# A change to a kernel

A Trainium2 kernel in raw Bass. Each change is traced through the code before it is run; then its result is given, and at the end why.

## The inputs

From the reference program:

~~~python
D_MODEL = 1024
BATCH = 1
SEQ = 1024
DEPTH = 1
HEAD_DIM = 64
BLOCK_Q = 128
NORM_EPS = 1e-6
NEG_INF = -1e30
ATTN_SCALE = HEAD_DIM ** -0.5
SWA_HEADS = 4
SWA_KV_HEADS = 2
SWA_GROUP = SWA_HEADS // SWA_KV_HEADS
SWA_WINDOW = 128
FOX_HEADS = 4
SB_HEADS = 4
DSA_HEADS = 4
IDX_HEADS = 4
IDX_DIM = 64
IDX_SCALE = IDX_DIM ** -0.5
DSA_TOPK_MAX = 256
T5_BUCKETS = 32
T5_MAX_DISTANCE = 128
T5_HEADS = SWA_HEADS + DSA_HEADS
N_BRANCHES = 4
BRANCH_WIDTH = 4 * HEAD_DIM
N_GROUPS = 4
EXPERTS_PER_GROUP = 8
N_EXPERTS = N_GROUPS * EXPERTS_PER_GROUP
EXPERT_FF = 512
TOP_K_IN_GROUP = 2
MOE_BLOCK = 128
IN_COLS = sum(IN_SPLITS)
kernel_name = 'hybrid_gated_swa_fox_stickbreak_dsa_hmoe'
_drawn_inputs = setup_inputs
def setup_inputs(seed: int = 0) -> dict:
    key = jax.random.key(seed)
    ks = jax.random.split(key, 17)
    f32 = jnp.float32
    nrm = lambda k, shp: jax.random.normal(k, shp, f32)
    return {
        'x': nrm(ks[0], (BATCH, SEQ, D_MODEL)),
        'norm_mix_g': 1.0 + 0.02 * nrm(ks[1], (DEPTH, D_MODEL)),
        'w_in': nrm(ks[2], (DEPTH, D_MODEL, IN_COLS)) * D_MODEL ** -0.5,
        'forget_bias': jax.random.uniform(ks[3], (DEPTH, FOX_HEADS), f32, 1.0, 5.0),
        'attn_sinks': 0.5 * nrm(ks[4], (DEPTH, SWA_HEADS)),
        'qk_gain': 1.0 + 0.02 * nrm(ks[5], (DEPTH, 3, 2, HEAD_DIM)),
        'w_branch': nrm(ks[6], (DEPTH, N_BRANCHES, BRANCH_WIDTH, D_MODEL)) * BRANCH_WIDTH ** -0.5,
        'w_out': nrm(ks[7], (DEPTH, D_MODEL, D_MODEL)) * D_MODEL ** -0.5,
        't5_table': 0.5 * nrm(ks[8], (T5_BUCKETS, T5_HEADS)),
        'norm_ffn_g': 1.0 + 0.02 * nrm(ks[9], (DEPTH, D_MODEL)),
        'w_router_group': nrm(ks[10], (DEPTH, D_MODEL, N_GROUPS)) * D_MODEL ** -0.5,
        'b_router_group': 0.01 * nrm(ks[11], (DEPTH, N_GROUPS)),
        'w_router_expert': nrm(ks[12], (DEPTH, D_MODEL, N_EXPERTS)) * D_MODEL ** -0.5,
        'b_router_expert': 0.01 * nrm(ks[13], (DEPTH, N_EXPERTS)),
        'w_expert_up': nrm(ks[14], (DEPTH, N_EXPERTS, D_MODEL, 2 * EXPERT_FF)) * D_MODEL ** -0.5,
        'w_expert_down': nrm(ks[15], (DEPTH, N_EXPERTS, EXPERT_FF, D_MODEL)) * EXPERT_FF ** -0.5,
    }
def setup_inputs(seed=0):
    import zlib
    import numpy as np
    out = dict(_drawn_inputs(seed))
    spreads = {}
    factors = {'attn_sinks': 200.0, 'qk_gain': 4.021, 'b_router_group': 10.437, 'b_router_expert': 3.004}
    for name, (base, spread) in spreads.items():
        noise = np.random.default_rng([zlib.crc32(name.encode()), seed]).standard_normal(out[name].shape)
        drawn = base * np.exp(spread * noise) if base else spread * noise
        out[name] = jnp.asarray(drawn.astype(out[name].dtype))
    for name, factor in factors.items():
        out[name] = (out[name] * factor).astype(out[name].dtype)
    return out
~~~

## The kernel

This version passes the check below. Parts that the changes do not touch are left out, as marked.

~~~python
from contextlib import ExitStack, contextmanager
import numpy as np
import concourse.bass as bass
from concourse import mybir
ALU = mybir.AluOpType
ACT = mybir.ActivationFunctionType
AX = mybir.AxisListType.X
F32 = mybir.dt.float32
FR = mybir.dt.float32r
BF16 = mybir.dt.bfloat16
I32 = mybir.dt.int32
U32 = mybir.dt.uint32
P = 128
D = 1024
T = 1024
KC = D // P
NT = T // P
HALF = 512
HD = 64
NH = 4
# ... lines 21 to 32 left out
BAND = 2 * P
# ... lines 34 to 37 left out
GROUPS, PER_GROUP, EXPERTS, FF = 4, 8, 32, 512
MAX_BLOCKS = 48
SLOTS = (MAX_BLOCKS + 4) * P
PAIR, RING, RAW = 2, 4, 12
UP_PAIRS, DOWN_PAIRS = KC // PAIR, FF // P // PAIR
PAIRS = UP_PAIRS + DOWN_PAIRS
# ... lines 44 to 47 left out
    def sem(name):
        made.append(nc.alloc_semaphore(name))
        return made[-1]
# ... lines 51 to 60 left out
def align_right(nc, c, name, size):
    gap = (nc.sbuf_top - size - PHASE) % LINE
    if gap:
        c.enter_context(nc.sbuf_tensor(name, [P, gap // 4], F32, side="right"))
def multiply(pe, out, lhs, rhs, after_first=None):
    for k, ((a_hi, a_lo), (b_hi, b_lo)) in enumerate(zip(lhs, rhs)):
# ... lines 67 to 69 left out
        if k == 0 and after_first is not None:
# ... lines 71 to 76 left out
def build(nc, a, out):
# ... lines 78 to 85 left out
    h2d = dram("h2d", (T, D))
    slots = dram("slots", (SLOTS, 2), I32)
    with ExitStack() as top:
        ident = top.enter_context(nc.sbuf_tensor("ident", [P, P], F32))
        lg = top.enter_context(nc.sbuf_tensor("lg", [P, NT, 36], F32))
        sem = top.enter_context(semaphores(nc))
        ring = WeightRing(nc, sem, next_address(nc))
        landed = [[sem(f"{name}_stored{s}") for s in range(2)] for name in ("x2", "h2")]
        g_stored = [sem(f"gates_stored{s}") for s in range(2)]
        with ExitStack() as joint:
            with ExitStack() as mem:
# ... lines 97 to 110 left out
                mix(nc, a, joint_sem, block, logged, ident, lg, slots_qk, selm, sel_at, oh_at, oh, ol, qkh, qkl, vtok, crow,
                    gatesT, out, h2d, landed, ring, g_stored)
            ring.add_parts(nc, top)
            eblk = top.enter_context(nc.sbuf_tensor("eblk", [1, MAX_BLOCKS + 2], I32))
            pairs = top.enter_context(nc.sbuf_tensor("pairs", [1, 1], I32))
            route_and_experts(nc, a, joint_sem, block, logged, ident, lg, eblk, pairs, slots, h2d, out, ring, landed)
class GateStream:
    def __init__(self, nc, c, sem):
        sb = lambda n, s, d=F32: c.enter_context(nc.sbuf_tensor(n, s, d))
        self.raw = [sb(f"gs_raw{s}", [P, KC * P]) for s in range(3)]
# ... lines 121 to 125 left out
        self.w_loaded = [sem(f"gs_w_loaded{s}") for s in range(3)]
        self.stored = sem("gs_stored")
        self.w_high = sem("gs_w_high")
        self.w_low = sem("gs_w_low")
V_ROWS = 3
V_PIECES = 4 + -(-KC // V_ROWS)
GATE_PIECE = V_PIECES + QK_CHUNKS
# ... lines 133 to 136 left out
def project(nc, a, ident, hT, stream, selm, sel_at, qkh, qkl, vtok):
# ... lines 138 to 141 left out
    with ExitStack() as c:
        sb = lambda n, s, d=F32: c.enter_context(nc.sbuf_tensor(n, s, d))
        sem = c.enter_context(semaphores(nc))
        raw, wh, wl = stream.raw, stream.wh, stream.wl
        w_loaded, w_high, w_low = stream.w_loaded, stream.w_high, stream.w_low
        xt = [sb(f"pj_x{s}", [P, D]) for s in range(3)]
        g = sb("pj_g", [P, D])
# ... lines 149 to 157 left out
        over_vh = lambda name, n, cols, d=F32: nc.alloc_sbuf_tensor_at(name, [P, cols], d, offset=vh_at + n * HALF * 4)
# ... lines 159 to 220 left out
        def parts_of(p):
            if p >= V_PIECES:
                c = p - V_PIECES
                return flat(wh[c % 2][:, :, :]), flat(wl[c % 2][:, :, :]), raw[p % 3][:, :]
            if p < 4:
                return flat(vh[:, 2 * p:2 * p + 2, :]), flat(vl[:, 2 * p:2 * p + 2, :]), raw[p % 3][:, 0:2 * V0]
            j = (p - 4) * V_ROWS
            n = min(V_ROWS, KC - j)
            return vh1[:, j:j + n, :], vl1[:, j:j + n, :], raw[p % 3][:, 0:n * V1].rearrange("p (k n) -> p k n", k=n)
        @block.sync
        def _(sp):
# ... lines 232 to 235 left out
            def load(p):
                if p >= 3:
                    sp.wait_ge(w_low, p - 2)
                if p < 4:
                    src, n = a["w_v0"][p], 2 * V0
                elif p < V_PIECES:
                    j = (p - 4) * V_ROWS
                    n = min(V_ROWS, KC - j) * V1
                    src = a["w_v1"][:, j * V1:j * V1 + n]
                elif p < GATE_PIECE:
                    src, n = a["w_qk"][p - V_PIECES], KC * P
                else:
                    src, n = a["w_gate"][p - GATE_PIECE], KC * P
                sp.dma_start(raw[p % 3][:, 0:n], src).then_inc(w_loaded[p % 3], 16)
            def store_v(n):
                half, t = divmod(n, NT)
                sp.wait_ge(v_evacuated, v_evacuations(n))
                f, w = (n_ // HD * (HD + 1) for n_ in ((0, V_SIDE[0]) if half == 0 else V_SIDE))
# ... lines 254 to 259 left out
            sp.dma_start(g[:, :], a["norm_mix_g"].to_broadcast([P, D])).then_inc(g_loaded, 16)
# ... lines 261 to 281 left out
            for k in range(QK_CHUNKS):
# ... lines 283 to 285 left out
                if k == IDX_Q + 1:
                    sp.wait_ge(stored, 32 * (IDX_Q + 2))
                    sp.wait_ge(v_multiplied, 2 * NT)
                    for part, qk in enumerate((qkh, qkl)):
                        rows = slice(part * HD, (part + 1) * HD)
                        sp.dma_start(iq[rows, :, :].bitcast(F32), qk[IDX_Q * P:(IDX_Q + 2) * P, :].rearrange(
                            "(h d) t -> d h t", d=HD)).then_inc(idx_loaded, 16)
                        for half in range(2):
                            sp.dma_start(ik[half * HD:(half + 1) * HD, part, :].bitcast(F32),
# ... lines 295 to 298 left out
        def _(pool):
# ... lines 300 to 313 left out
            def low(p):
                pool.wait_ge(w_high, p + 1)
                hi, lo, src = parts_of(p)
                pool.tensor_tensor(lo, src, hi.bitcast(F32), ALU.subtract).then_inc(w_low, 1)
# ... lines 318 to 320 left out
        def _(act):
            act.preload_act_table_set("natural_log_exp_and_others")
            def root(t):
# ... lines 324 to 326 left out
                act.activation(ls[:, t:t + 1], ss[:, t:t + 1], ACT.Ln, scale=1.0 / D, bias=EPS).then_inc(x_act, 1)
# ... lines 328 to 332 left out
            def high(p):
                act.wait_ge(w_loaded[p % 3], 16 * (p // 3 + 1))
                if p >= V_PIECES + 2:
                    act.wait_ge(multiplied[1], p - V_PIECES - 1)
                hi, _, src = parts_of(p)
                act.activation(hi, src, ACT.Copy).then_inc(w_high, 1)
# ... lines 339 to 421 left out
        def _(dve):
# ... lines 423 to 445 left out
            def evacuate(k, h):
                cols = slice(h * HALF, (h + 1) * HALF)
# ... lines 448 to 450 left out
                if k == DSA_K:
                    dve.wait_ge(inverted, h + 1)
                    normal, plain = slice(0, HD), slice(HD, P)
# ... lines 454 to 519 left out
            assert rounds[0] == EARLY_ROUNDS, rounds
            dve.wait_ge(picked, 2 + 4 * EARLY_ROUNDS)
        @block.tensor
        def _(pe):
# ... lines 524 to 557 left out
            def half(k, h, between={}):
                pe.wait_ge(w_low, V_PIECES + k + 1)
# ... lines 560 to 563 left out
                cols = slice(h * HALF, (h + 1) * HALF)
# ... lines 565 to 573 left out
            def v_tile(n, halves, w, between={}):
                rows = slice(n % NT * P, (n % NT + 1) * P)
# ... lines 576 to 579 left out
                for q in range(KC):
                    if n == 0 and q % 2 == 0:
                        pe.wait_ge(w_low, q // 2 + 1)
                    pe.matmul(bank[:, 0:w], hT[0][:, q, rows], halves[0][:, q, :], start=(q == 0), stop=False)
                    pe.matmul(bank[:, 0:w], hT[0][:, q, rows], halves[1][:, q, :], start=False, stop=False)
                    last = pe.matmul(bank[:, 0:w], hT[1][:, q, rows], halves[0][:, q, :], start=False, stop=(q == KC - 1))
# ... lines 586 to 594 left out
            pe.wait_ge(w_low, V_PIECES)
            for n in range(NT, 2 * NT):
                v_tile(n, (vh1, vl1), V1)
            half(0, 0)
            half(0, 1, {3: turn_fg})
            half(1, 0, {6: lambda: means(0, 0)})
            half(1, 1, {1: lambda: means(0, 1)})
            for k in range(2, QK_CHUNKS):
# ... lines 603 to 610 left out
                for h in range(2):
                    half(k, h, hooks[h])
            pe.wait_ge(w_low, GATE_PIECE + 1)
            pe.wait_ge(rectified, len(UNITS))
            side = QK_CHUNKS % 2
            for h in range(2):
                cols = slice(h * HALF, (h + 1) * HALF)
                multiply(pe, si[:, cols], [(wh[side][:, q, :], wl[side][:, q, :]) for q in range(KC)],
                         [(hT[0][:, q, cols], hT[1][:, q, cols]) for q in range(KC)])
def select_and_gate(nc, a, hT, stream, slots, selm, sel_at, qkh, qkl, gatesT, crow, t5line, g_stored):
    with ExitStack() as c:
        sb = lambda n, s, d=F32: c.enter_context(nc.sbuf_tensor(n, s, d))
        sem = c.enter_context(semaphores(nc))
# ... lines 624 to 638 left out
        raw, wh, wl = stream.raw, stream.wh, stream.wl
        w_loaded, w_high, w_low = stream.w_loaded, stream.w_high, stream.w_low
# ... lines 641 to 663 left out
        place = lambda k: (GATE_PIECE + k) % 3
# ... lines 665 to 667 left out
        def _(sp):
            def load(k):
                sp.wait_ge(w_low, GATE_PIECE + k - 2)
                sp.dma_start(raw[place(k)][:, :], a["w_gate"][k]).then_inc(w_loaded[place(k)], 16)
# ... lines 672 to 694 left out
        def _(pool):
# ... lines 696 to 702 left out
            def low(k):
                pool.wait_ge(w_high, GATE_PIECE + k + 1)
                w2 = wh[side(k)][:, :, :].rearrange("p k n -> p (k n)")
                pool.tensor_tensor(wl[side(k)][:, :, :].rearrange("p k n -> p (k n)"), raw[place(k)][:, :],
                                   w2.bitcast(F32), ALU.subtract).then_inc(w_low, 1)
# ... lines 708 to 713 left out
            for v in range(2):
                for h in range(NH):
                    src = bass.AP(t5line.tensor, (v * NH + h) * T5_LINE, [[1, P], [1, BAND]])
                    pool.dma_start(reversed_[:, v * NH + h, :], src).then_inc(reversed_loaded, 16)
# ... lines 718 to 728 left out
            pool.wait_ge(w_low, GATE_PIECE + 9)
# ... lines 730 to 745 left out
        def _(act):
# ... lines 747 to 752 left out
            def high(k):
                act.wait_ge(w_loaded[place(k)], raw_count(k))
                act.wait_ge(gated, k * 2 - 2)
                act.activation(wh[side(k)][:, :, :], raw[place(k)][:, :].rearrange("p (k n) -> p k n", k=KC),
# ... lines 757 to 770 left out
        def _(dve):
# ... lines 772 to 793 left out
            for number, pair in enumerate(PICK_PAIRS):
                pick_rounds = TOPK // 8
                accs = [selm[:, sel_at[i]:sel_at[i] + i + 1, :].rearrange("p b k -> p (b k)") for i in pair]
                if number == 0:
                    pick_rounds -= EARLY_ROUNDS
                    dve.sem_inc(picked, 2)
# ... lines 800 to 804 left out
                with dve.Fori(0, pick_rounds) as rnd:
                    for j, acc in enumerate(accs):
                        dve.wait_ge(picked, rnd * 4 + n - 1 + j)
                        dve.sem_inc(wait_carrier, 1)
                        dve.max(top8[j][:, :], acc).then_inc(picked, 1)
                    for j, acc in enumerate(accs):
                        dve.wait_ge(picked, rnd * 4 + n + 1 + j)
                        dve.sem_inc(wait_carrier, 1)
# ... lines 813 to 818 left out
                if number == 1:
# ... lines 820 to 825 left out
                    for h in range(NH):
                        half = slice(h % 2 * BAND, (h % 2 + 1) * BAND)
                        dve.tensor_scalar(slots.t5[:, NH + h, :], tp[2 + h // 2][:, half], slots.far[:, h:h + 1], None,
# ... lines 829 to 834 left out
        def _(pe):
            pe.sem_inc(gated, 2)
            for k in range(NG):
                pe.wait_ge(w_low, GATE_PIECE + k + 1)
                for h in range(2):
# ... lines 840 to 843 left out
                    cols = slice(h * HALF, (h + 1) * HALF)
# ... lines 845 to 861 left out
        self.sem, self.n = sem, 0
# ... lines 863 to 913 left out
def load_head(sp, slots, H, qkh, qkl, crow):
# ... lines 915 to 919 left out
    for half in range(2):
        rows = slice(half * HD, (half + 1) * HD)
        sp.dma_start(slots.q[s][rows, :].bitcast(F32), q[half]).then_inc(slots.loaded[s], 16)
        sp.dma_start(slots.kh[s][rows, :].bitcast(F32), k[0]).then_inc(slots.loaded[s], 16)
        if kind != "fox":
            sp.dma_start(slots.kl[s][rows, :].bitcast(F32), k[1]).then_inc(slots.loaded[s], 16)
# ... lines 926 to 933 left out
def mix(nc, a, sem, block, logged, ident, lg, slots, selm, sel_at, oh_at, oh, ol, qkh, qkl, vtok, crow, gatesT, out, h2d, landed, ring, gates_stored):
# ... lines 935 to 938 left out
    def add_o_group(u, w):
        H, i = ATT_UNITS[w]
        order = TILES[HEADS[H][0]]
        if H % 2 == 1 and all(later // 4 != i // 4 for later in order[order.index(i) + 1:]):
# ... lines 943 to 959 left out
    with ExitStack() as c:
        sb = lambda n, s, d=F32: c.enter_context(nc.sbuf_tensor(n, s, d))
        slots.add(nc, c, (2, 3))
        over = lambda n, s, at, d=F32: nc.alloc_sbuf_tensor_at(n, s, d, offset=at)
# ... lines 964 to 1004 left out
        class Split:
            def __init__(self, name, high_at, low_at):
                self.raw = over(f"{name}_raw", [P, T], low_at)
# ... lines 1008 to 1017 left out
        in_oh = lambda name, n: over(name, [P, D], oh_at + n * ROW)
# ... lines 1019 to 1025 left out
        assert ring.raw_at[IN_ROUTE[1]] + 2 * ROW <= oh_at
        assert oh_at + 11 * ROW <= ring.raw_at[IN_ROUTE[2]] and ring.raw_at[IN_ROUTE[3]] + 2 * ROW <= oh_at + 2 * KC * ROW
# ... lines 1028 to 1092 left out
        def o_parts(g):
            pair, half, _ = groups[g][2]
            H = 2 * pair
            chunk = 2 * branch[HEADS[H][0]] + HEADS[H][1] // 2
            return [part_[:, chunk, half * HALF:(half + 1) * HALF] for part_ in (oh, ol, o_raw)]
        last_of = lambda kind: (KINDS.index(kind) + 1) * PER_KIND - 1
        @block.sync
        def _(sp):
            def load_v(kind):
                first, last = v_head(kind, 0) * (HD + 1), (v_head(kind, NH - 1) + 1) * (HD + 1)
                place, h = v_place[kind]
                at = h * (HD + 1)
                sp.dma_start(place[:, :, at:at + last - first], vtok[:, first:last].rearrange("(b p) d -> p b d", p=P)).then_inc(v_loaded[kind], 16)
            def load_wb(k):
                sp.dma_start(wb[k % 2].raw[:, :], a["w_br"][k]).then_inc(wb_loaded[k % 2], 16)
# ... lines 1108 to 1110 left out
            def load_wo(k):
                sp.dma_start(wo[k].raw[:, :], a["w_out"][:, k, :]).then_inc(wo_loaded[k], 16)
# ... lines 1113 to 1145 left out
                load_gate(n)
                if j == 1 and k + 1 <= 5:
                    load_wo(k + 1)
            sp.wait_ge(multiplied, NP - NB)
            load_wo(6)
            sp.wait_ge(multiplied, NP)
            load_wo(7)
            sp.dma_start(gcol[:, :], a["ffn_gain_cols"]).then_inc(small_loaded, 16)
            sp.dma_start(br[:, :], a["b_router"].to_broadcast([P, 36])).then_inc(small_loaded, 16)
            load_x(0)
            load_x(1)
            sp.dma_start(wr[:, :, :], a["w_router"]).then_inc(small_loaded, 16)
            sp.dma_start(g[:, :], a["norm_ffn_g"].to_broadcast([P, D])).then_inc(small_loaded, 16)
            for tile in range(NT):
                s = tile % 2
                sp.wait_ge(x2_made, tile + 1 + (tile == LAST))
                if tile + 2 < NT:
# ... lines 1163 to 1174 stand in the diff
                pool.memset(keep[s][:, T:T + 1], 1.0).then_inc(made, 1)
            pool.wait_ge(made, 2)
            for stored in gates_stored:
                pool.wait_ge(stored, 16 * NP // 2)
            slots.zero(pool, (2, 3))
            pool.wait_ge(slots.zeroed, 8)
            for n in o_group.values():
                after_group(pool, copied, n)
                hi, lo, raw = o_parts(n)
                pool.tensor_tensor(lo, raw, hi.bitcast(F32), ALU.subtract).then_inc(o_low, 1)
            for k in range(2, KC):
                pool.wait_ge(multiplied, NB * (k - 1))
                pool.dma_start(wb[k % 2].raw[:, :], a["w_br"][k]).then_inc(wb_late[k % 2], 16)
        @block.scalar
        def _(act):
            def soften(u):
# ... lines 1191 to 1214 left out
            def copy_turned(g, u):
# ... lines 1216 to 1218 left out
                if b is None:
                    hi, _, raw = o_parts(g)
                    act.activation(hi, flat(t_ps[g % 2]), ACT.Copy)
                    act.activation(raw, flat(t_ps[g % 2]), ACT.Copy).then_inc(done, 1)
# ... lines 1223 to 1226 left out
            def wb_hi(k):
# ... lines 1228 to 1231 left out
                act.activation(wb[k % 2].high[:, :], wb[k % 2].raw[:, :], ACT.Copy).then_inc(wb_high, 1)
            def wo_hi(k):
                act.wait_ge(wo_loaded[k], 16)
                act.activation(wo[k].high[:, :], wo[k].raw[:, :], ACT.Copy).then_inc(wo_high, 1)
# ... lines 1236 to 1276 left out
            for tile in range(LAST):
                square(tile, slice(0, D), ss[:, tile:tile + 1], tile + 1)
                act.wait_ge(squared, tile + 1)
                invert(tile, ss[:, tile:tile + 1], 1.0 / D, EPS)
                copy(tile, 0, KC, tile + 1)
            square(LAST, slice(0, HALF), ss[:, LAST:LAST + 1], NT)
            copy(LAST, 0, KC // 2, NT)
            square(LAST, slice(HALF, D), ss[:, NT:NT + 1], NT + 1)
            act.wait_ge(squared, NT + 1)
            act.wait_ge(half_mean, 1)
            invert(LAST, ss[:, NT:NT + 1], 1.0 / D, ss[:, LAST:LAST + 1])
            copy(LAST, KC // 2, KC, NT + 1)
        @block.vector
        def _(dve):
# ... lines 1291 to 1337 left out
            def finish(u):
# ... lines 1339 to 1342 left out
                place = o[:, i, H % 2 * HD:(H % 2 + 1) * HD]
# ... lines 1344 to 1350 left out
                dve.tensor_scalar(place, O[:, 0:HD], rden[u % 2][:, 0:1], None, ALU.mult).then_inc(done, 1)
            def low_part(pair):
                return dve.tensor_tensor(pair.low[:, :], pair.raw[:, :], pair.high[:, :].bitcast(F32), ALU.subtract)
# ... lines 1354 to 1432 left out
            for tile in range(LAST):
                if tile:
                    log(tile - 1)
                add_x(tile, slice(0, D), tile + 1)
# ... lines 1437 to 1440 left out
            add_x(LAST, slice(0, HALF), NT)
            dve.wait_ge(squared, NT)
            dve.tensor_scalar(ss[:, LAST:LAST + 1], ss[:, LAST:LAST + 1], 1.0 / D, EPS, ALU.mult, ALU.add).then_inc(half_mean, 1)
            add_x(LAST, slice(HALF, D), NT + 1)
# ... lines 1445 to 1447 left out
        def _(pe):
# ... lines 1449 to 1481 left out
            def turn_o(g):
                u, _, (pair, half, w) = groups[g]
                after(pe, finished, w)
                after_group(pe, copied, g - 2)
                for j in range(4):
                    last = pe.transpose(t_ps[g % 2][:, j, :], place_of(2 * pair)[:, half * 4 + j, :], ident[:, :])
# ... lines 1488 to 1512 left out
            def branch_product(n):
# ... lines 1514 to 1524 left out
                for h in range(2):
                    cols = slice(h * HALF, (h + 1) * HALF)
# ... lines 1527 to 1534 left out
            def partial(tile, k, h, first, final):
                s = tile % 2
                cols = slice(h * HALF, (h + 1) * HALF)
# ... lines 1538 to 1582 left out
            pe.wait_ge(x2_made, LAST - 1)
            for h in range(2):
                for k in range(KC):
                    last = partial(LAST, k, h, k == 0, k == KC - 1)
                    if k == KC - 1:
                        last.then_inc(projected, 1)
                    if h == 0 and k == 3:
                        turn_x2(LAST - 1, 0, KC, LAST)
                    if h == 1 and k == 1:
                        route(LAST - 1, 0, KC, LAST)
                    if h == 1 and k == 5:
                        turn_x2(LAST, 0, KC // 2, NT)
            turn_x2(LAST, KC // 2, KC, NT + 1)
            route(LAST, 0, KC // 2, NT)
            route(LAST, KC // 2, KC, NT + 1)
class WeightRing:
    ORDER = (2, 3, 0, 1, 6, 7, 8, 9, 4, 5, 10, 11)
# ... lines 1600 to 1608 stand in the diff
    def add_parts(self, nc, c):
        sb = lambda n, s, d=F32: c.enter_context(nc.sbuf_tensor(n, s, d))
        assert next_address(nc) == self.base
        sb("ex_raw_place", [P, (self.end - self.base) // 4])
        self.wh = [sb(f"ex_wh{r}", [P, PAIR, D], FR) for r in range(RING)]
# ... lines 1614 to 1623 stand in the diff
    dve.tensor_tensor(ring.wl[r][:, :, :], ring.raw[slot][:, :, :], ring.wh[r][:, :, :].bitcast(F32),
                      ALU.subtract).then_inc(ring.w_low, 1)
def route_and_experts(nc, a, sem, block, logged, ident, lg, eblk, pairs, slots, h2d, out, ring, landed):
    with ExitStack() as c:
        sb = lambda n, s, d=F32: c.enter_context(nc.sbuf_tensor(n, s, d))
        E8 = [P, NT, PER_GROUP]
        rank4 = sb("rt_rank4", [P, GROUPS])
        rank8 = sb("rt_rank8", [P, PER_GROUP])
        gs = sb("rt_gs", [P, NT, GROUPS])
        goh = sb("rt_goh", [P, NT, GROUPS])
        m0 = sb("rt_m0", [P, NT, 1])
        m1 = sb("rt_m1", [P, NT, 1])
        m2 = sb("rt_m2", [P, NT, 1])
        peak = sb("rt_peak", [P, NT, 1])
        gsum = sb("rt_gsum", [P, NT, 1])
        pg = sb("rt_pg", [P, NT, 1])
        ein = sb("rt_ein", E8)
# ... lines 1641 to 1645 left out
        full = sb("rt_full", [P, 2, NT, EXPERTS], BF16)
        ones = sb("rt_ones", [P, P], BF16)
        before = sb("rt_before", [P, P], BF16)
        steps = sb("rt_steps", [P, NT])
        count = sb("rt_count", [P, EXPERTS])
        nblk = sb("rt_nblk", [P, EXPERTS])
        bend = sb("rt_bend", [P, EXPERTS])
        base = sb("rt_base", [P, EXPERTS])
# ... lines 1654 to 1663 left out
        stride = sb("rt_stride", [P, EXPERTS])
        own = sb("rt_own", [P, 1])
        first = sb("rt_first", [P, EXPERTS])
        to_end = sb("rt_to_end", [P, EXPERTS])
        bcmp = sb("rt_bcmp", [P, EXPERTS])
        ebcol = sb("rt_ebcol", [P, 1])
        half = sb("rt_half", [1, 1])
# ... lines 1671 to 1674 left out
        wh, wl = ring.wh, ring.wl
        w_loaded, w_high, w_low, used = ring.w_loaded, ring.w_high, ring.w_low, ring.used
# ... lines 1677 to 1679 left out
        xg = [sb(f"ex_xg{s}", [P, D]) for s in range(2)]
        xa = [sb(f"ex_xa{s}", [P, D]) for s in range(2)]
# ... lines 1682 to 1691 left out
        yp = c.enter_context(nc.psum_tensor("ex_yp", [P, D], F32))
        ids_ps = c.enter_context(nc.psum_tensor("rt_ids", [P, FOUND, 2], F32))
        prod = xa[1][:, 0:2 * NT * EXPERTS].rearrange("p (k t e) -> p k t e", k=2, t=NT)
        by_group = xa[1][:, 512:768].rearrange("p (t q j) -> p t q j", t=NT, q=GROUPS)
        slot = xa[1][:, 768:1024].rearrange("p (t e) -> p t e", t=NT)
# ... lines 1697 to 1703 left out
        cmp = xa[1][:, 512:768].rearrange("p (e t) -> p e t", e=EXPERTS)
        ranks = yp[:, 0:NT * EXPERTS].rearrange("p (t e) -> p t e", t=NT)
        sums = yp[:, HALF:HALF + NT * EXPERTS].rearrange("p (t e) -> p t e", t=NT)
# ... lines 1707 to 1736 left out
        a_high = sem("ex_a_high")
        a_low = sem("ex_a_low")
        scaled = sem("ex_scaled")
        last_made = sem("ex_last_made")
        sv = slots.rearrange("(b p) a -> b p a", p=P)
        trips = lambda eng: eng.value_load(pairs[0:1, 0:1], min_val=EXPERTS // 2 - 1, max_val=MAX_BLOCKS // 2 - 1)
        position = lambda b, j: (b + 1) * PAIRS + j
        place = lambda s, j: ((s + 1) % 2 * PAIRS + j) % RAW
        SKIPPED = UP_PAIRS
        LAST_SLOT = place(1, PAIRS - 1)
        LAST_RING = LAST_SLOT % RING
        CONSTS = 16
        marks = {}
        @block.sync
        def _(sp):
            sp.wait_ge(logged, NT)
# ... lines 1753 to 1778 stand in the diff
            dve.sem_inc(scaled, 1)
            dve.sem_inc(ring.w_low, FIRST)
            done = [0]
            def step(ins):
                done[0] += 1
                ins.then_inc(d, 1)
                dve.wait_ge(d, done[0])
            bc = lambda ap, shape: ap.to_broadcast(shape)
            gate = [entry[:, k, :, 1:2].bitcast(F32) for k in range(2)]
            G4 = [P, NT, GROUPS]
            QJ = [P, NT, GROUPS, PER_GROUP]
            g = lg[:, :, 0:GROUPS]
            e = lg[:, :, GROUPS:GROUPS + EXPERTS].rearrange("p t (q j) -> p t q j", q=GROUPS)
            def first_max(oh, scores, top, rank, work, k):
                step(dve.tensor_tensor(work, scores, bc(top, [P, NT, k]), ALU.is_equal))
                step(dve.tensor_tensor(work, work, rank.unsqueeze(1).to_broadcast([P, NT, k]), ALU.mult))
# ... lines 1795 to 1819 left out
            S = [P, EXPERTS, NT]
# ... lines 1821 to 1828 left out
            E = [P, NT, EXPERTS]
            step(dve.scalar_tensor_tensor(slot, ranks, P - 0.5, base[:, :].unsqueeze(1).to_broadcast(E), ALU.is_ge, ALU.mult))
            step(dve.tensor_tensor(slot, slot, ranks, ALU.add))
            step(dve.tensor_tensor(slot, slot, first[:, :].unsqueeze(1).to_broadcast(E), ALU.add))
            step(dve.tensor_tensor(prod, full[:, :, :, :], slot.unsqueeze(1).to_broadcast([P, 2, NT, EXPERTS]), ALU.mult))
# ... lines 1834 to 1856 left out
            step(dve.tensor_tensor(halfc[:, :], bend[0:1, EXPERTS - 1:EXPERTS].to_broadcast([1, MAX_BLOCKS // 2]),
                                   evens[:, :], ALU.is_gt))
            step(dve.tensor_reduce(half[:, :], halfc[:, :], AX, ALU.add))
            step(dve.tensor_scalar(pairs[:, :], half[:, :], -1.0, None, ALU.add))
# ... lines 1861 to 1881 left out
            def low_in_route(p):
                dve.wait_ge(ring.w_high, p + 1)
                split_low(dve, ring, p, p % RING)
            def low(b, s, j, skipped=0):
                dve.wait_ge(w_high, position(b, j) + 1 - skipped)
                split_low(dve, ring, place(s, j), place(s, j) % RING)
# ... lines 1888 to 1897 left out
            low_in_route(IN_ROUTE[0])
            x_lo(0, 0)
            for p in IN_ROUTE[1:]:
# ... lines 1901 to 1905 left out
            gate_up(0, position(0, 0))
# ... lines 1907 to 1911 left out
            with dve.Fori(0, n) as it:
                for s in range(2):
# ... lines 1914 to 1920 left out
                    gate_up(b + 1, position(b, UP_PAIRS))
# ... lines 1922 to 1927 left out
            gate_up(n * 2 + 1, position(n * 2, UP_PAIRS))
            low(n * 2 + 1, 1, UP_PAIRS, SKIPPED)
            a_lo(n * 2 + 1, xh[0], xl[0])
            for i in range(PAIR):
                dve.wait_ge(w_high, position(n * 2 + 1, UP_PAIRS + 1) + 1 + i - SKIPPED)
                dve.tensor_tensor(wl[LAST_RING][:, i, :], ring.raw[LAST_SLOT][:, i, :],
                                  wh[LAST_RING][:, i, :].bitcast(F32), ALU.subtract).then_inc(w_low, 1)
        @block.gpsimd
        def _(pool):
# ... lines 1937 to 1947 left out
            pool.wait_ge(zeroed, 5)
            const(pool.affine_select(out=before[:, :], in_=before[:, :], compare_op=ALU.is_gt, fill=0.0, base=0,
                                     pattern=[[1, P]], channel_multiplier=-1))
            const(pool.memset(ones[:, :], 1.0))
            const(pool.memset(steps[:, 0:1], 4.0 * T))
            const(pool.affine_select(out=own[:, :], in_=own[:, :], compare_op=ALU.is_ge, fill=0.0, base=EXPERTS - 1,
                                     pattern=[[0, 1]], channel_multiplier=-1))
            const(pool.iota(first[:, :], pattern=[[P, EXPERTS]], base=0, channel_multiplier=0, **F))
            const(pool.iota(to_end[:, :], pattern=[[-P, EXPERTS]], base=(EXPERTS - 1) * P, channel_multiplier=0, **F))
            const(pool.memset(stride[:, EXPERTS - 1:EXPERTS], 0.0))
            const(pool.iota(number[:, :, 0], pattern=[[0, NT]], base=-P, channel_multiplier=1, **F))
            const(pool.iota(number[:, :, 1], pattern=[[P, NT]], base=P - T, channel_multiplier=0, **F))
            const(pool.iota(spot[:, :], pattern=[[1, P]], base=0, channel_multiplier=0, **F))
            const(pool.iota(bcol[:, :], pattern=[[0, 1]], base=-EXPERTS, channel_multiplier=1, **F))
            const(pool.iota(evens[:, :], pattern=[[2, MAX_BLOCKS // 2]], base=-EXPERTS, channel_multiplier=0, **F))
            for q in range(2):
# ... lines 1964 to 1970 stand in the diff
            def load_ids(tile, b, loaded):
                pool.dma_start(tile[:, :], sv[bass.ds(b, 1)].rearrange("a p n -> p (a n)")).then_inc(loaded, 16)
            def gather(s, loads):
                pool.wait_ge(ids_x_loaded[s], loads)
                pool.sem_inc(wait_carrier, 1)
                pool.indirect_dma_start(xg[s][:, :], None, h2d[:, :],
                                        bass.IndirectOffsetOnAxis(ap=ids_x[s][:, 0:1], axis=0), **rows).then_inc(gathered[s], 16)
            def scatter(b, s, ids=None):
                pool.wait_ge(scaled, b + 2)
                pool.sem_inc(wait_carrier, 1)
                pool.indirect_dma_start(out[:, :], bass.IndirectOffsetOnAxis(
                    ap=ids_o[s][:, 0:1] if ids is None else ids, axis=0), xa[s][:, :], None, compute_op=ALU.add, **rows).then_inc(scattered[s], 16)
            def gather_found(b):
                pool.wait_ge(ids_ready, b + 1)
                pool.indirect_dma_start(xg[b % 2][:, :], None, h2d[:, :],
                                        bass.IndirectOffsetOnAxis(ap=found[:, b:b + 1], axis=0), **rows).then_inc(gathered[b % 2], 16)
# ... lines 1987 to 2008 left out
            def rows_ahead(b, s, it):
                pool.wait_ge(x_turned, b + 3)
                pool.sem_inc(wait_carrier, 1)
                gather(s, it * 16 + 16)
                pool.wait_ge(gathered[1 - s], it * 16 + 32 + 16 * s)
                pool.sem_inc(wait_carrier, 1)
                load_ids(ids_x[1 - s], b + 5, ids_x_loaded[1 - s])
            def next_list(b, s, it):
                pool.wait_ge(scattered[1 - s], it * 16 + 16 * s)
                pool.sem_inc(wait_carrier, 1)
# ... lines 2019 to 2031 left out
                    scatter(b, s)
            next_list(n * 2, 0, n)
            scatter(n * 2, 0)
            pool.wait_ge(scattered[0], n * 16 + 16)
            pool.sem_inc(wait_carrier, 1)
            scatter(n * 2 + 1, 1)
            pool.wait_ge(scattered[1], n * 16 + 16)
            pool.sem_inc(wait_carrier, 1)
            for s in range(2):
                pool.wait_ge(gathered[s], n * 16 + 32)
                pool.sem_inc(wait_carrier, 1)
            pool.wait_ge(ids_x_loaded[0], n * 16 + 16)
            pool.sem_inc(wait_carrier, 1)
        @block.scalar
        def _(act):
            act.wait_ge(logged, NT)
# ... lines 2048 to 2054 stand in the diff
            for p in IN_ROUTE[:3]:
                high_in_route(p)
            act.wait_ge(d, marks["ratio"])
            act.activation(rinv[:, :, :], ratio[:, :, :], ACT.Exp).then_inc(e_done, 1)
            high_in_route(IN_ROUTE[3])
            def find(b):
                for k in range(2):
                    for t in range(NT):
                        act.activation(at_spot[b][k][:, t, :], spot[:, :], ACT.Abs, scale=-1.0,
                                       bias=far[b][:, k, t:t + 1]).then_inc(measured, 1)
                for k in range(2):
                    act.wait_ge(measured, (b - 2) * 2 * NT + (k + 1) * NT)
                    last = act.activation(at_spot[b][k], at_spot[b][k], ACT.Relu, scale=-1.0, bias=1.0)
                last.then_inc(spotted, 1)
            act.wait_ge(consts, CONSTS)
            act.wait_ge(d, marks["far"])
# ... lines 2071 to 2077 stand in the diff
                return it * 16 + 16 + 16 * s
            def x_hi(b, s):
                act.wait_ge(x_turned, b + 1)
                act.activation(xh[s][:, :, :], xp[:, :, :], ACT.Copy).then_inc(x_high, 1)
            def silu(b):
                act.wait_ge(g_made, b + 1)
                act.activation(gl[:, :], gp[:, :], ACT.Silu).then_inc(silu_done, 1)
            def a_hi(b, high=ah):
                act.wait_ge(a_turned, b + 1)
                act.activation(high[:, 0:FC, :], ap_[:, :, :], ACT.Copy).then_inc(a_high, 1)
            def scale(b, s, it, last_down):
                if isinstance(it, int):
                    act.wait_ge(gates_ready, 1)
                    act.wait_ge(ids_summed, FOUND)
                    gates = gate_found[:, s:s + 1]
                else:
                    act.wait_ge(ids_o_loaded[s], it * 16)
# ... lines 2095 to 2108 left out
            def trip(it):
                for s in range(2):
                    b = it * 2 + s
                    high(b, s, 3, loads(it, s))
                    a_hi(b)
                    high(b, s, 4, loads(it, s))
                    high(b, s, 5, loads(it, s))
                    x_hi(b + 2, s)
                    high(b + 1, 1 - s, 0, loads(it + s, 1 - s))
                    silu(b + 1)
                    high(b + 1, 1 - s, 1, loads(it + s, 1 - s))
                    high(b + 1, 1 - s, 2, loads(it + s, 1 - s))
                    scale(b, s, it, position(b, PAIRS))
            trip(0)
            with act.Fori(1, n) as it:
                trip(it)
            high(n * 2, 0, 3, loads(n, 0))
            a_hi(n * 2)
# ... lines 2127 to 2133 stand in the diff
            silu(n * 2 + 1)
            a_hi(n * 2 + 1, xh[0])
            last_wait(UP_PAIRS + 1)
            for i in range(PAIR):
                act.activation(wh[LAST_RING][:, i, :], ring.raw[LAST_SLOT][:, i, :], ACT.Copy).then_inc(w_high, 1)
            scale(n * 2, 0, n, position(n * 2, PAIRS))
            act.wait_ge(ids_o_loaded[1], n * 16)
            act.wait_ge(scattered[1], n * 16)
            for h, bank in enumerate((gp, upp)):
                act.wait_ge(last_made, h + 1)
                last = act.activation(xa[1][:, h * HALF:(h + 1) * HALF], bank[:, :], ACT.Copy,
                                      scale=ids_o[1][:, 1:2].bitcast(F32))
            last.then_inc(scaled, 1)
        @block.tensor
        def _(pe):
            pe.wait_ge(logged, NT)
            pe.sem_inc(ring.used, FIRST)
# ... lines 2151 to 2158 left out
            for t in range(NT - 1):
                for k in range(2):
                    earlier = full[:, k, t:t + 1, :].to_broadcast([P, NT - 1 - t, EXPERTS])
# ... lines 2162 to 2199 left out
            def products(r, banks, left, k0, j, last_pair, made=None):
                hi, lo = left
                for i in range(PAIR):
                    k = k0 + i
                    final = last_pair and i == PAIR - 1
                    for h, bank in enumerate(banks):
                        cols = slice(h * HALF, (h + 1) * HALF)
# ... lines 2207 to 2209 left out
                        if final and made is not None and h == 0:
                            last.then_inc(made, 1)
                last.then_inc(used, 1)
            def up(b, s, first, r0, between=None):
# ... lines 2214 to 2216 left out
                for j in range(UP_PAIRS):
                    pe.wait_ge(w_low, first + j + 1)
                    products((r0 + j) % RING, (gp[:, :], upp[:, :]), (xh[s], xl[s]), j * PAIR, j, j == UP_PAIRS - 1, g_made)
                    if between is not None:
                        between(j)
            def down(b, s, between=None):
                pe.wait_ge(a_low, b + 1)
                pe.wait_ge(scaled, b + 1)
                for j in range(UP_PAIRS, PAIRS):
                    pe.wait_ge(w_low, position(b, j) + 1)
                    products(place(s, j) % RING, (yp[:, 0:HALF], yp[:, HALF:D]), (ah, al), (j - UP_PAIRS) * PAIR, j, j == PAIRS - 1)
                    if between is not None:
# ... lines 2229 to 2249 left out
            with pe.Fori(0, n) as it:
                for s in range(2):
                    b = it * 2 + s
                    up(b + 1, 1 - s, position(b, 0), place(s, 0), lambda j: turn_x(b + 2, s, it * 16 + 32) if j == 1 else None)
                    down(b, s)
                    turn_a(b + 1)
            up(n * 2 + 1, 1, position(n * 2, 0), place(0, 0))
            down(n * 2, 0, lambda j: turn_a(n * 2 + 1) if j == UP_PAIRS else None)
            pe.wait_ge(a_low, n * 2 + 2)
            pe.wait_ge(w_low, position(n * 2 + 1, UP_PAIRS) + 1 - SKIPPED)
            for k in range(FC):
                r = place(1, UP_PAIRS + k // PAIR) % RING
                if k >= PAIR:
                    pe.wait_ge(w_low, position(n * 2 + 1, UP_PAIRS + 1) + 1 + k - PAIR - SKIPPED)
                for h, bank in enumerate((gp[:, :], upp[:, :])):
                    cols = slice(h * HALF, (h + 1) * HALF)
                    pe.matmul(bank, xh[0][:, k, :], wh[r][:, k % PAIR, cols], start=(k == 0), stop=False)
                    pe.matmul(bank, xh[0][:, k, :], wl[r][:, k % PAIR, cols], start=False, stop=False)
                    last = pe.matmul(bank, xl[0][:, k, :], wh[r][:, k % PAIR, cols], start=False, stop=(k == FC - 1))
                    if k == FC - 1:
                        last.then_inc(last_made, 1)
def lay_out(inputs):
    offs = np.cumsum([0, 256, 128, 128, 256, 256, 256, 4, 256, 256, 256, 256, 64, 64, 256, 64, 4, 4096])
    (a_q, a_k, a_v, f_q, f_k, f_v, f_g, s_q, s_k, s_v, d_q, d_k, d_v, i_q, i_k, i_w, gates) = offs[:-1]
    w = np.asarray(inputs["w_in"])[0]
    rows = lambda m: np.ascontiguousarray(m.reshape(-1, P, m.shape[-1]).transpose(1, 0, 2))
    zeros = lambda n: np.zeros((D, n), w.dtype)
    cols = [w[:, d_k:d_k + 64], w[:, i_k:i_k + 64], w[:, i_q:i_q + 256], w[:, a_q:a_q + 384], w[:, f_q:f_q + 512],
            w[:, d_q:d_q + 256], w[:, s_q:s_q + 512]]
    w_qk = np.concatenate(cols, 1).reshape(KC, P, QK_CHUNKS, P).transpose(2, 1, 0, 3).reshape(QK_CHUNKS, P, KC * P)
    w_v = np.concatenate([w[:, f_v:f_v + 256], w[:, s_v:s_v + 256], w[:, a_v:a_v + 128], w[:, d_v:d_v + 64],
                          w[:, f_g:f_g + NH], w[:, i_w:i_w + NH]], 1)
    w_v0 = w_v[:, 0:V_SIDE[0]].reshape(4, 2, P, V_SIDE[0]).transpose(0, 2, 1, 3).reshape(4, P, 2 * V_SIDE[0])
    w_v1 = rows(w_v[:, V_SIDE[0]:]).reshape(P, -1)
    w_gate = w[:, gates:].reshape(KC, P, 4, KC, P).transpose(3, 2, 1, 0, 4).reshape(4 * KC, P, KC * P)
    w_br = np.asarray(inputs["w_branch"])[0].reshape(4, 2, P, KC, P).transpose(3, 2, 0, 1, 4)
    g = np.asarray(inputs["qk_gain"])[0]
    gain_cols = np.ones((P, QK_CHUNKS), g.dtype)
    for m, (q, k) in enumerate(((SWA_Q, SWA_K), (FOX_Q, FOX_K), (DSA_Q, DSA_K))):
        gain_cols[:, q:q + 2] = np.tile(g[m, 0], 2)[:, None]
        gain_cols[:, k:k + 2 if m == 1 else k + 1] = np.tile(g[m, 1], 2)[:, None]
    gain_cols[HD:, DSA_K] = 1
    gain_cols[:, IDX_Q:IDX_Q + 2] = SCALE
    gain_cols[:, SB_Q:SB_Q + 2] = SCALE
    onehot = np.zeros((N_BUCKETS + 1, 2, T5_LINE), g.dtype)
    for m in range(BAND + P - 1):
        dist = BAND - 1 - m
        n = max(dist, 1)
        large = 16 + int(np.log(np.float32(n) / 16) / np.log(8.0) * 16) if n >= 16 else 0
        bucket = max(dist, 0) if dist < 16 else min(large, N_BUCKETS - 1)
        onehot[N_BUCKETS if dist < 0 or dist >= P else bucket, 0, m] = 1
        onehot[N_BUCKETS if dist < 0 else bucket, 1, m] = 1
# ... lines 2302 to 2310 stand in the diff
        "w_qk": w_qk, "w_v0": w_v0, "w_v1": w_v1, "w_gate": w_gate, "w_br": w_br.reshape(KC, P, 4 * 2 * P), "gain_cols": gain_cols,
        "w_out": rows(np.asarray(inputs["w_out"])[0]),
        "forget_bias": np.asarray(inputs["forget_bias"]).reshape(NH, 1),
        "attn_sinks": np.asarray(inputs["attn_sinks"]).reshape(1, NH),
        "t5_table": inputs["t5_table"], "t5_onehot": onehot, "ones": np.ones((1, T), g.dtype),
        "ffn_gain_cols": np.asarray(inputs["norm_ffn_g"]).reshape(KC, P).T,
        "norm_ffn_g": np.asarray(inputs["norm_ffn_g"]).reshape(1, D),
        "w_router": rows(w_r), "b_router": b_r.reshape(1, 36),
        "w_expert": w_expert,
    }
    return {n: np.ascontiguousarray(v) for n, v in arrays.items()}
def kernel(**inputs):
    import concourse.bacc as bacc
    from concourse.bass_utils import run_bass_kernel_spmd
    nc = bacc.Bacc("TRN2", target_bir_lowering=False, num_devices=1)
    arrays = lay_out(inputs)
    a = {n: nc.dram_tensor(f"in_{n}", v.shape, mybir.dt.from_np(v.dtype), kind="ExternalInput").ap()
         for n, v in arrays.items()}
    out = nc.dram_tensor("out_x", (T, D), F32, kind="ExternalOutput").ap()
    build(nc, a, out)
    r = run_bass_kernel_spmd(nc, [{f"in_{n}": v for n, v in arrays.items()}], core_ids=[0])
    return r.results[0]["out_x"].reshape(1, T, D)
~~~

## The check

Each version is built for the chip and then run in the instruction-level simulator with its race detector on. The run must end, and the outputs must be finite and agree with the reference within bounds. A version can fail by a data race, a semaphore race, a deadlock, NaN or inf, wrong values, a read of memory that it has not written, or a refusal by the build. The simulator fills memory that was never written with NaN and refuses most reads of bytes that still belong to an earlier tile.

## Change 1, to the kernel above

~~~diff
--- before.py
+++ after.py
@@ -1163,12 +1163,11 @@
                     load_x(tile + 2)
                 sp.dma_start(tiles(out)[tile], x2[s][:, :]).then_inc(x2_stored[s], 16)
                 if tile == LAST:
-                    for j in range(UP_PAIRS, PAIRS):
-                        load_pair(sp, a, ring, PAIRS + j, 0, j)
+                    load_quad(sp, a, ring, PAIRS + UP_PAIRS, 0, UP_PAIRS // 2)
                 sp.wait_ge(h2_made, tile + 1)
                 sp.dma_start(tiles(h2d)[tile], h2[s][:, :]).then_inc(h2_stored[s], 16)
-                if 1 <= tile <= len(IN_ROUTE):
-                    load_pair(sp, a, ring, IN_ROUTE[tile - 1], 0, tile - 1)
+                if tile in (1, 3):
+                    load_quad(sp, a, ring, IN_ROUTE[tile - 1], 0, tile // 2)
         @block.gpsimd
         def _(pool):
             for s in range(2):
@@ -1600,9 +1599,11 @@
     def __init__(self, nc, sem, base):
         size = PAIR * D * 4
         self.raw_at = {g: base + n * size for n, g in enumerate(self.ORDER)}
-        self.raw = [nc.alloc_sbuf_tensor_at(f"ex_raw{g}", [P, PAIR, D], F32, offset=self.raw_at[g]) for g in range(RAW)]
+        assert all(self.raw_at[g + 1] == self.raw_at[g] + size for g in range(0, RAW, 2))
+        self.quads = [nc.alloc_sbuf_tensor_at(f"ex_raw{q}", [P, 2 * PAIR, D], F32, offset=self.raw_at[2 * q]) for q in range(RAW // 2)]
+        self.raw = [self.quads[g // 2][:, g % 2 * PAIR:(g % 2 + 1) * PAIR, :] for g in range(RAW)]
         self.base, self.end = base, base + RAW * size
-        self.w_loaded = [sem(f"ex_w_loaded{g}") for g in range(RAW)]
+        self.w_loaded = [sem(f"ex_w_loaded{q}") for q in range(RAW // 2)]
         self.w_high = sem("ex_w_high")
         self.w_low = sem("ex_w_low")
         self.used = sem("ex_used")
@@ -1614,10 +1615,12 @@
         self.wl = [sb(f"ex_wl{r}", [P, PAIR, D], FR) for r in range(RING)]
 FIRST = 2
 IN_ROUTE = (2, 3, 4, 5)
-def load_pair(sp, a, ring, slot, e, j):
+def load_quad(sp, a, ring, slot, e, q, half=None):
     view = a["w_expert"]
     src = view[e] if isinstance(e, int) else view[bass.ds(e, 1)].rearrange("a j p f -> (a j) p f")
-    sp.dma_start(ring.raw[slot][:, :, :].rearrange("p k f -> p (k f)"), src[j]).then_inc(ring.w_loaded[slot], 16)
+    rows = slice(0, 2 * PAIR) if half is None else slice(half * PAIR, (half + 1) * PAIR)
+    sp.dma_start(ring.quads[slot // 2][:, rows, :].rearrange("p k f -> p (k f)"),
+                 src[q][:, rows.start * D:rows.stop * D]).then_inc(ring.w_loaded[slot // 2], 16)
 def split_high(act, ring, slot, r):
     act.activation(ring.wh[r][:, :, :], ring.raw[slot][:, :, :], ACT.Copy).then_inc(ring.w_high, 1)
 def split_low(dve, ring, slot, r):
@@ -1753,26 +1756,26 @@
             for stored in landed:
                 for s in range(2):
                     sp.wait_ge(stored[s], 16 * NT // 2)
-            for j in range(UP_PAIRS):
-                load_pair(sp, a, ring, place(0, j), 1, j)
+            for j in range(0, UP_PAIRS, 2):
+                load_quad(sp, a, ring, place(0, j), 1, j // 2)
             sp.wait_ge(planned, 1)
             sp.wait_ge(gathered[0], 16)
             n = trips(sp)
             expert = lambda b: sp.value_load(eblk[0:1, bass.ds(b, 1)], min_val=0, max_val=EXPERTS - 1)
             def step(b, s):
                 e = expert(b + 1)
-                for j in range(PAIRS):
+                for j in range(0, PAIRS, 2):
                     if j == UP_PAIRS:
                         e = expert(b)
-                    sp.wait_ge(w_low, position(b, j) - RAW + 1)
-                    load_pair(sp, a, ring, place(s, j), e, j)
+                    sp.wait_ge(w_low, position(b, j + 1) - RAW + 1)
+                    load_quad(sp, a, ring, place(s, j), e, j // 2)
             with sp.Fori(0, n) as it:
                 step(it * 2 + 1, 1)
                 step(it * 2 + 2, 0)
             e = expert(n * 2 + 1)
             for j in range(UP_PAIRS, PAIRS):
                 sp.wait_ge(w_low, position(n * 2 + 1, j) - RAW + 1)
-                load_pair(sp, a, ring, place(1, j), e, j)
+                load_quad(sp, a, ring, place(1, j), e, j // 2, j % 2)
         @block.vector
         def _(dve):
             dve.wait_ge(logged, NT)
@@ -1964,7 +1967,6 @@
                 const(pool.iota(entry[:, q, :, 0], pattern=[[P, NT]], base=0, channel_multiplier=1))
             pool.dma_start(slots.rearrange("(p n) a -> p n a", p=P), empty[:, :, :]).then_inc(emptied, 16)
             pool.sem_inc(ring.w_loaded[0], 16)
-            pool.sem_inc(ring.w_loaded[1], 16)
             for tile in xg:
                 pool.memset(tile[:, :], 0.0).then_inc(cleared, 1)
             rows = dict(bounds_check=T - 1, oob_is_err=False)
@@ -2048,7 +2050,7 @@
             act.sem_inc(ring.w_high, FIRST)
             act.preload_act_table_set("natural_log_exp_and_others")
             def high_in_route(p):
-                act.wait_ge(ring.w_loaded[p], 16)
+                act.wait_ge(ring.w_loaded[p // 2], 16)
                 split_high(act, ring, p, p % RING)
             act.wait_ge(d, marks["group"])
             act.activation(gs[:, :, :], gs[:, :, :], ACT.Exp).then_inc(e_done, 1)
@@ -2071,7 +2073,7 @@
             find(2)
             act.preload_act_table_set("silu_and_others")
             def high(b, s, j, loads):
-                act.wait_ge(w_loaded[place(s, j)], loads)
+                act.wait_ge(w_loaded[place(s, j) // 2], loads)
                 act.wait_ge(used, position(b, j) - RING + 1)
                 split_high(act, ring, place(s, j), place(s, j) % RING)
             def loads(it, s):
@@ -2127,7 +2129,7 @@
             high(n * 2, 0, 4, loads(n, 0))
             high(n * 2, 0, 5, loads(n, 0))
             def last_wait(j):
-                act.wait_ge(w_loaded[place(1, j)], loads(n, 1))
+                act.wait_ge(w_loaded[place(1, j) // 2], loads(n, 1) + (j - UP_PAIRS) * 16)
                 act.wait_ge(used, position(n * 2, j - 1))
             last_wait(UP_PAIRS)
             split_high(act, ring, place(1, UP_PAIRS), place(1, UP_PAIRS) % RING)
@@ -2302,9 +2304,9 @@
     w_r = np.concatenate([np.asarray(inputs["w_router_group"])[0], np.asarray(inputs["w_router_expert"])[0],
                           zeros(P - GROUPS - EXPERTS)], 1)
     b_r = np.concatenate([np.asarray(inputs["b_router_group"])[0], np.asarray(inputs["b_router_expert"])[0]])
-    in_pairs = lambda m, n: np.asarray(m)[0].reshape(EXPERTS, n, PAIR, P, D).transpose(0, 1, 3, 2, 4)
-    w_expert = np.concatenate([in_pairs(inputs["w_expert_up"], UP_PAIRS), in_pairs(inputs["w_expert_down"], DOWN_PAIRS)],
-                              1).reshape(EXPERTS, PAIRS, P, PAIR * D)
+    in_quads = lambda m, n: np.asarray(m)[0].reshape(EXPERTS, n // 2, 2 * PAIR, P, D).transpose(0, 1, 3, 2, 4)
+    w_expert = np.concatenate([in_quads(inputs["w_expert_up"], UP_PAIRS), in_quads(inputs["w_expert_down"], DOWN_PAIRS)],
+                              1).reshape(EXPERTS, PAIRS // 2, P, 2 * PAIR * D)
     arrays = {
         "x": np.asarray(inputs["x"]).reshape(NT, P, D),
         "norm_mix_g": np.asarray(inputs["norm_mix_g"]).reshape(1, D),
~~~

### Trace

1. Hunks in order.
 - mix, sync: slots 10 and 11 come in one `load_quad` at tile LAST; slots 2/3 at tile 1, slots 4/5 at tile 3.
 - WeightRing: six `quads` of `[P, 4, D]`, `raw` becomes slices of them, `w_loaded` shrinks from 12 to 6.
 - `load_quad` replaces `load_pair`, with an optional `half`.
 - route sync: quad loads for slots 6..9, a step of 2 in `step`, and a tail of two half loads.
 - gpsimd: one `sem_inc` on `w_loaded` removed.
 - scalar: waits indexed by `// 2`; `last_wait` adds `(j - UP_PAIRS) * 16`.
 - lay_out: `w_expert` becomes `[32, 3, P, 4096]`.

2. Geometry. `size` = 2*1024*4 = 8192 B. ORDER places slots 2,3,0,1,6,7,8,9,4,5,10,11 at multiples 0..11 of it. Pairs (0,1) sit at 2,3; (2,3) at 0,1; (4,5) at 8,9; (6,7) at 4,5; (8,9) at 6,7; (10,11) at 10,11. The new assert holds for all six, and each quad covers 16384 B, exactly its two old slots. No address moves.

3. Host layout. UP_PAIRS = 4, DOWN_PAIRS = 2, PAIRS = 6. `in_quads` gives 2 up quads and 1 down quad, 3 in all, matching `PAIRS // 2`. Row chunk k of quad q is weight chunk 4q+k, so slot half 0 holds pair 2q and half 1 holds pair 2q+1. At LAST the index `UP_PAIRS // 2` = 2 is the down quad. In `load_quad`, `rows` = 0:4 gives source columns 0:4096; half 1 gives 2048:4096 and raw rows 2:4. Shapes agree, and `(a j) p f` still leaves `[3, P, 4096]`.

4. Do the earlier in-route loads hit live bytes? Slot 3 now loads after `h2_made` 2 instead of 3, slot 5 after 4 instead of 5. Slots 4 and 5 lie in the asserted range from `oh_at + 11 * ROW` up to the end of oh/ol. Those branch operands are finished once a full output projection exists, since it contracts over all KC chunks, and `x2_made` of tile 1 precedes the load. Slot 3 lies below `oh_at`, next to slot 2, which was already loaded at tile 1. Its former occupants are declared in left-out lines; nothing printed shows a use between these two points.

5. Semaphore totals. `place(0,j)` = 6+j, `place(1,j)` = j. Quad 0 gets 16 from the gpsimd increment and then 16 from the first trip's load: 32. Quad 1 gets 16 in route plus 16: 32. Quad 2 the same. `loads(0,1)` = 32. Quads 3 and 4 have 16 before the loop and quad 5 has 16 from tile LAST; `loads(0,0)` = 16. The removed increment on `w_loaded[1]` would now have over-counted quad 1, so its removal fits. In a middle trip it=2, s=1 the wait is 64: 32 plus two further trips of 16, as loaded.

6. Can a quad load overwrite an unread slot? In `step`, the wait is `position(b, j + 1) - RAW + 1`. For b=1, j=0 it is 13-12+1 = 2, met by FIRST = 2. For j=2 it is 15-11 = 4, so positions 2 and 3 (slots 2, 3) have had their low part taken; each low also waited for `w_high`. For j=4 it is 6, covering slots 4 and 5. Both old halves are consumed before the overwrite. Two scalar waits now read one count per quad, but the second asks for a value the first already reached, and the next load of that quad waits for both lows. That pattern is ordered.

7. Could the later wait deadlock? Loading positions p and p+1 needs the low part of p-11 only, about ten positions behind. Those lows need products on slots already loaded, never p itself. No cycle appears.

8. The tail, slots 4 and 5. Sync runs `for j in range(UP_PAIRS, PAIRS)` with `load_quad(sp, a, ring, place(1, j), e, j // 2, j % 2)`. j=4: half 0, wait `w_low` >= (2n+2)*6+4-11 = 12n+5. j=5: half 1, wait 12n+6. Both DMAs add 16 to `w_loaded[2]`. The bytes differ (raw rows 0:2 and 2:4), and half 0 may be written while slot 5's old data is still being read, which is disjoint.

9. What does the count look like? Before the tail quad 2 stands at 16 + 16n. After both DMAs it stands at 16n+48. `loads(n,1)` = 16n+32. `last_wait(4)` waits for 16n+32 and `last_wait(5)` for 16n+48. The latter is the full total and sound.

10. Does anything keep DMA two's increments out of the first wait? DMA two is gated only by `w_low` >= 12n+6, that is, the low part of position 12n+5 = `position(2n-1, 5)`, the previous occupant of slot 5. Scalar reaches `last_wait(UP_PAIRS)` only after `high(n * 2, 0, 5, ...)`, position 12n+11, several splits later. So sync can have both DMAs in flight before that wait, and no line makes sync wait for half 0 or for scalar's read of it. With n=15 the count starts at 256 and the wait is 272; 8 increments from each DMA meet it.

11. Would same-queue issue save it? The Trainium skill's page "DMA: Bandwidth & Descriptors" says completion is not FIFO per issuing engine, each DMA raises its semaphore by up to sixteen independent +1 writes, and two in flight on one semaphore can satisfy a wait for the first before it has landed. Both here are `sp.dma_start` with 128 partitions, spread on sixteen engines. The wait is therefore ambiguous, and `split_high` of slot 4 could read bytes not yet landed. The old code had `w_loaded[4]` and `w_loaded[5]` apart, and the merge lost exactly that separation. The added `* 16` fixes totals but not identity.

12. Remaining places. `ring.raw[LAST_SLOT][:, i, :]` with LAST_SLOT = 5 now indexes a slice of quad 2, rows 2 and 3, correct. `high_in_route(p)` for p = 2..5 waits 16 on quads 1, 1, 2, 2; one DMA each, and the next load of quad 1 or 2 needs `w_low` of 4 or 6, after those reads. The gpsimd increment and the loop's load on quad 0 are both needed for the first wait of 32, so neither can stand in for the other.

13. Weighing. Layout, addresses, totals and overwrite order all hold. The fault is the tail wait on `w_loaded[2]` at 16n+32, which increments of two unordered DMAs can meet; it is a structural ordering fault in every run. A possible data race on slot 4 is its consequence, since the only edge to that read is this ambiguous wait. Expected: a semaphore race reported at the tail of the expert loop.

Verdict before the run: it fails with a semaphore race (chance of passing: 12 in 100).

### Result

The version failed with a semaphore race.

~~~text
SemaphoreRace: Activation (I-12022) waits for semaphore $102 ex_w_loaded2 >= 272, which can be met by SP (I-11161) (incremented it to 272) and also by SP (I-11169) (incremented it to 288): on hardware the wait may pass after either.
~~~

## Trying a fix

Steps 8 to 11 found this fault: `ex_w_loaded2` >= 272 is `last_wait(UP_PAIRS)` with n = 15, and SP I-11161 and I-11169 are the two half loads that raise it to 272 and 288. The second half needs its own semaphore, which keeps both DMAs in flight.

~~~diff
--- before.py
+++ after.py
@@ -1605,4 +1605,5 @@
         self.base, self.end = base, base + RAW * size
         self.w_loaded = [sem(f"ex_w_loaded{q}") for q in range(RAW // 2)]
+        self.last_loaded = sem("ex_last_loaded")
         self.w_high = sem("ex_w_high")
         self.w_low = sem("ex_w_low")
@@ -1621,5 +1622,5 @@
     rows = slice(0, 2 * PAIR) if half is None else slice(half * PAIR, (half + 1) * PAIR)
     sp.dma_start(ring.quads[slot // 2][:, rows, :].rearrange("p k f -> p (k f)"),
-                 src[q][:, rows.start * D:rows.stop * D]).then_inc(ring.w_loaded[slot // 2], 16)
+                 src[q][:, rows.start * D:rows.stop * D]).then_inc(ring.last_loaded if half == 1 else ring.w_loaded[slot // 2], 16)
 def split_high(act, ring, slot, r):
     act.activation(ring.wh[r][:, :, :], ring.raw[slot][:, :, :], ACT.Copy).then_inc(ring.w_high, 1)
@@ -2130,5 +2131,8 @@
             high(n * 2, 0, 5, loads(n, 0))
             def last_wait(j):
-                act.wait_ge(w_loaded[place(1, j) // 2], loads(n, 1) + (j - UP_PAIRS) * 16)
+                if j == UP_PAIRS:
+                    act.wait_ge(w_loaded[place(1, j) // 2], loads(n, 1))
+                else:
+                    act.wait_ge(ring.last_loaded, 16)
                 act.wait_ge(used, position(n * 2, j - 1))
             last_wait(UP_PAIRS)
~~~

Only half 0 can now take `w_loaded[2]` from 256 to 272, and `last_loaded` gets one increment of 16 and one wait for 16. Half 0 is ordered after the loads counted by the earlier wait of 256, through `w_low` of slot 4. One semaphore is added where change 1 removed six. The remaining risk is a later fault that the reported one hid, or a conflict in left-out lines over the earlier route loads; both look small. Chance of passing: 88 in 100.

The patched version passed the check.

The run confirms that separate semaphores for the two tail halves suffice for the check; the patched version was not run on a chip. The patch cures the fault: each of the two waits now names one DMA. It adds no wait, so both halves can still be in flight, and the quad loads stay. It costs one more semaphore. No printed line shows another quad loaded in halves, so no further place needs mending.

## Why change 1 failed

The rule comes from the message and from the skill page "DMA: Bandwidth & Descriptors": two DMAs in flight on one semaphore can fill each other's count. By that page a chip could be harmed too: mixed partial increments can meet the first wait while slot 4's bytes are still missing, and `split_high` can then read stale weights. No chip run shows it. Before the change, one `w_loaded` per slot protected these lines.

The trace in hindsight. Steps 8 to 11 decided it, and they hold. Step 4 rested on left-out lines for slot 3's former occupants. The patched version keeps the early slot 3 and slot 5 loads and passes, which settles that doubt for the simulator's check only. The quad addresses, the host layout and the wider overwrite wait of steps 2, 3 and 6 also stand in the patched version.

To carry over. When per-slot DMA semaphores are merged because transfers are merged, look for any place that still issues the parts as separate DMAs: if both can be in flight, a wait for the first one's count on the shared semaphore does not identify the first.
